# A change to a kernel

A Trainium2 kernel in raw Bass. Each change is traced through the code before it is run; then its result is given, and at the end why.

## The inputs

From the reference program:

~~~python
D_MODEL = 1024
BATCH = 1
SEQ = 256
DEPTH = 2
DEC_BATCH = 8
DEC_SEQ = 8
PAST_LEN = 2048
PAGE_SIZE = 128
HEAD_DIM = 64
ROT_DIM = HEAD_DIM // 4
ROPE_THETA = 500000.0
DIL_PAIRS = ((128, 1), (512, 4), (2048, 16))
N_GROUPS_A = 3
HEADS_PER_GROUP_A = 4
A_OUT = HEADS_PER_GROUP_A * HEAD_DIM
N_HEADS_B = 8
N_KV_B = 2
GQA_B = N_HEADS_B // N_KV_B
WINDOW_B = 128
B_Q = N_HEADS_B * HEAD_DIM
B_KV = N_KV_B * HEAD_DIM
IN_COLS = N_GROUPS_A * 3 * A_OUT + B_Q + 2 * B_KV + 2 * D_MODEL
D_FF = ((8 * D_MODEL // 3 + 127) // 128) * 128
BLK = 128
NORM_EPS = 1e-6
NEG = -1e30
SCALE = HEAD_DIM ** -0.5
kernel_name = "hybrid_dilated_sinkgqa_macaron_decode_step"
_drawn_inputs = setup_inputs
def setup_inputs(seed: int = 0) -> dict:
    key = jax.random.key(seed)
    ks = iter(jax.random.split(key, 24))
    f32 = jnp.float32
    def nrm(shape, scale):
        return jax.random.normal(next(ks), shape, f32) * scale
    def gain(shape):
        return 1.0 + 0.05 * jax.random.normal(next(ks), shape, f32)
    inp = {}
    inp["x_prompt"] = nrm((BATCH, SEQ, D_MODEL), 1.0)
    inp["x_sample"] = nrm((DEC_BATCH, DEC_SEQ, D_MODEL), 1.0)
    inp["cache_a1"] = nrm((DEPTH, DEC_BATCH, min(DIL_PAIRS[0][0], PAST_LEN), 2, HEADS_PER_GROUP_A, HEAD_DIM), 1.0)
    inp["cache_a2"] = nrm((DEPTH, DEC_BATCH, min(DIL_PAIRS[1][0], PAST_LEN), 2, HEADS_PER_GROUP_A, HEAD_DIM), 1.0)
    inp["cache_a3"] = nrm((DEPTH, DEC_BATCH, min(DIL_PAIRS[2][0], PAST_LEN), 2, HEADS_PER_GROUP_A, HEAD_DIM), 1.0)
    inp["cache_b"] = nrm((DEPTH, DEC_BATCH, min(WINDOW_B, PAST_LEN), 2, N_KV_B, HEAD_DIM), 1.0)
    inp["norm_ffn1"] = gain((DEPTH, D_MODEL))
    inp["ffn1_gate"] = nrm((DEPTH, D_MODEL, D_FF), D_MODEL ** -0.5)
    inp["ffn1_up"] = nrm((DEPTH, D_MODEL, D_FF), D_MODEL ** -0.5)
    inp["ffn1_down"] = nrm((DEPTH, D_FF, D_MODEL), D_FF ** -0.5)
    inp["norm_mix"] = gain((DEPTH, D_MODEL))
    inp["w_in"] = nrm((DEPTH, D_MODEL, IN_COLS), D_MODEL ** -0.5)
    inp["sinks"] = nrm((DEPTH, N_HEADS_B), 0.5)
    inp["w_branch_a"] = nrm((DEPTH, A_OUT, D_MODEL), A_OUT ** -0.5)
    inp["w_branch_b"] = nrm((DEPTH, B_Q, D_MODEL), B_Q ** -0.5)
    inp["w_out"] = nrm((DEPTH, D_MODEL, D_MODEL), D_MODEL ** -0.5)
    inp["norm_ffn2"] = gain((DEPTH, D_MODEL))
    inp["ffn2_gate"] = nrm((DEPTH, D_MODEL, D_FF), D_MODEL ** -0.5)
    inp["ffn2_up"] = nrm((DEPTH, D_MODEL, D_FF), D_MODEL ** -0.5)
    inp["ffn2_down"] = nrm((DEPTH, D_FF, D_MODEL), D_FF ** -0.5)
    inp["norm_final"] = gain((D_MODEL,))
    return inp
def setup_inputs(seed=0):
    import zlib
    import numpy as np
    out = dict(_drawn_inputs(seed))
    spreads = {}
    factors = {'sinks': 8.0}
    for name, (base, spread) in spreads.items():
        noise = np.random.default_rng([zlib.crc32(name.encode()), seed]).standard_normal(out[name].shape)
        drawn = base * np.exp(spread * noise) if base else spread * noise
        out[name] = __import__('jax').numpy.asarray(drawn.astype(out[name].dtype))
    for name, factor in factors.items():
        out[name] = (out[name] * factor).astype(out[name].dtype)
    return out
~~~

## The kernel

This version passes the check below. Parts that the changes do not touch are left out, as marked.

~~~python
from contextlib import ExitStack
import numpy as np
import concourse.bass as bass
from concourse import mybir
F32 = mybir.dt.float32
F32R = mybir.dt.float32r
ALU = mybir.AluOpType
ACT = mybir.ActivationFunctionType
P = 128
DEPTH = 2
D = 1024
SEQ = 256
NB, NT = 8, 8
TOK = SEQ + NB * NT
HD = 64
KD = D // P
F = ((8 * D // 3 + 127) // 128) * 128
KF = F // P
DILS = ((128, 1), (512, 4), (2048, 16))
NG = len(DILS)
# ... lines 21 to 23 left out
HALF = 32
CT = 13
# ... lines 26 to 37 left out
START_UNITS = (0, 2, 5, 7)
XPARTS = 4
R_GU, R_DN = (0, 68), (44, 112)
# ... lines 41 to 48 stand in the diff
K_UNITS = [u for u in KV_UNITS if COLS[u][0] == "k"]
QK_UNITS = [u for u, c in enumerate(COLS) if c[0] in "qk"]
G_UNITS = [u for u, c in enumerate(COLS) if c[0] in ("ga", "gb")]
def qk_slot(kind, g, c):
    if g == 3:
        return 0 if kind == "k" else 1 + c
# ... lines 55 to 63 stand in the diff
KV_RING = 3
N_KV = 1 + 4 * CT
K_FULL = (0, CT, CT + 1)
N_QM = CT + 2
def mixer_steps():
    steps, unit_at, tile_at = [], [0], [1]
    def unit(with_tile=False):
        u = unit_at[0]
        if u == N_IN:
# ... lines 73 to 135 stand in the diff
    steps.append(("Y", SA0 + 1))
    unit()
    steps += [("X", SA0 + 1), ("W", SA0 + 1)]
    while unit_at[0] < N_IN:
# ... lines 140 to 148 stand in the diff
        if kind == "U":
# ... lines 150 to 156 stand in the diff
C_MB = C_MA + NG * SEQ
C_SA = C_MB + SEQ
N_SA = NG * (P + HALF)
C_SB = C_SA + N_SA
N_SB = P + HALF
C_ID = C_SB + N_SB
N_C = C_ID + P
def constants():
    c = np.zeros((P, N_C), np.float32)
    rot = HD // 4
    half = rot // 2
# ... lines 168 to 190 left out
    b = (np.arange(P) // NT % 4)[:, None]
    c[:, C_SB:C_SB + P] = np.where(r > t, 0, NEG)
    c[:, C_SB + P:C_SB + N_SB] = np.where((nb == b) & (s <= t), 0, NEG)
# ... lines 194 to 199 stand in the diff
BK_DN = 4
BK_WO = 5
BK_BR = ((0, 1), (3, 4))
def build(nc, a):
    ctx = ExitStack()
    with ctx:
        def sb(name, shape, dt=F32, where=ctx):
            return where.enter_context(nc.sbuf_tensor(name, shape, dt))
        def sem(name):
            return ctx.enter_context(nc.semaphore(name))
# ... lines 210 to 230 left out
        gate = sb("gate", [P, 2 * KD, TOK])
        ohi = sb("ohi", [P, BR_TILES, TOK], F32R)
        olo = sb("olo", [P, BR_TILES, TOK], F32R)
        with ExitStack() as att:
            kvc = sb("kvc", [P, KV_RING, NB * P], F32, att)
            vb = sb("vb", [P, NB, P], F32, att)
            qk = sb("qk", [P, 17, TOK], F32, att)
            vtok = sb("vtok", [P, 2, 7 * P], F32, att)
            vnew = sb("vnew", [HALF, 2, 7 * P], F32, att)
            kst = sb("kst", [P, 2, 4 * P], F32, att)
            qm_mem = sb("qm_mem", [P, 2 * 4 * CT * HALF], F32, att)
            e = sb("e", [P, 2, NG * SEQ], F32, att)
            pts = sb("pts", [P, 2, NG * SEQ], F32, att)
            ptn = sb("ptn", [HALF, 2, NG * P], F32, att)
            sts = sb("sts", [P, 4 * P], F32, att)
            osb = sb("osb", [P, 2 * P], F32, att)
            t1 = sb("t1", [P, 2, TOK], F32, att)
# ... lines 248 to 263 left out
        ps = ctx.enter_context(nc.psum_tensor("ps", [P, 8, 512], F32))
        passed = sem("passed")
        x_in = [sem(f"x_in{n}") for n in range(XPARTS)]
# ... lines 267 to 288 left out
        t1_done = sem("t1_done")
        shuf_done = sem("shuf_done")
        shs_done = sem("shs_done")
        rope_done = sem("rope_done")
        qm_zero = sem("qm_zero")
        qm_done = sem("qm_done")
        pm_zero = sem("pm_zero")
        kvt_done = sem("kvt_done")
        kvtok_done = sem("kvtok_done")
        kst_out = [sem(f"kst_out{s}") for s in range(2)]
        v_out = sem("v_out")
        gexp_done = sem("gexp_done")
        gadd_done = sem("gadd_done")
        gate_ready = sem("gate_ready")
        vb_in = sem("vb_in")
        kvc_in = [sem(f"kvc_in{s}") for s in range(KV_RING)]
        kvc_used = sem("kvc_used")
        sts_done = sem("sts_done")
# ... lines 307 to 315 left out
        s_pts = sem("s_pts")
# ... lines 317 to 324 left out
        y_done = sem("y_done")
        copy_out = sem("copy_out")
        y_out = sem("y_out")
        block = ctx.enter_context(nc.Block())
        ident = const[:, C_ID:C_ID + P]
        def at(v):
            return bass.ds(v, 1)
        def plain(eng):
            eng.sem_inc(passed, 1)
        def segments(i):
            kind, _, t = ITEMS[i]
# ... lines 336 to 345 left out
        def out_halves(half, hh, o):
            r = slice(HD * hh, HD * (hh + 1))
            s0 = SEQ + HALF * half
# ... lines 349 to 354 stand in the diff
                eng.wait_ge(s_new, L * 2 + m - SA0 + 1)
            elif m >= 0:
                eng.wait_ge(s_pv, L * NI + OUT_ORDER.index(m) + 1)
        def score_number(n):
            return n if n < SA0 else n - 2
        def kvc_wait(eng, L, n):
            s = n % KV_RING
            per_layer = (N_KV - s + KV_RING - 1) // KV_RING
            eng.wait_ge(kvc_in[s], (L * per_layer + n // KV_RING + 1) * 16)
# ... lines 364 to 366 left out
        def _(sp):
# ... lines 368 to 381 left out
            def ffn_loads(L, f):
# ... lines 383 to 392 left out
                first = 1 - f
# ... lines 394 to 397 left out
                with sp.Fori(0, KD // 2) as i:
                    for o in range(2):
# ... lines 400 to 403 left out
                        rows = slice(o * P // 2, (o + 1) * P // 2)
# ... lines 405 to 411 left out
            def store_kv(L, n):
                kind, g, c = COLS[KV_UNITS[n]]
                name = ("a1", "a2", "a3", "b")[g]
                kv = 0 if kind == "k" else 1
                heads = P * c
                sp.wait_ge(kvtok_done, L * 14 + n + 1)
                if kind == "k":
                    nk = K_UNITS.index(KV_UNITS[n])
                    src, new, done = kst[:, nk % 2, 0:2 * P], kst[0:HALF, nk % 2, 2 * P:4 * P], kst_out[nk % 2]
                    src = src.rearrange("p (t f) -> p t f", t=2)
                    new = new.rearrange("p (t f) -> p t f", t=2)
                else:
                    src, new, done = (v[:, :, v_slot(g, c) * P:(v_slot(g, c) + 1) * P] for v in (vtok, vnew)), None, v_out
                    src, new = tuple(src)
                t0 = 0 if g in (1, 2) else 1
                dst = a[f"new_{name}_prompt"].rearrange("l n (t p) v h d -> l p (n t) v (h d)", p=P)
                dst = dst[at(L), :, :, kv, heads:heads + P].rearrange("l p t f -> (l p) t f")
                sp.dma_start(dst, src[:, t0:2, :]).then_inc(done, 16)
                dst = a[f"new_{name}_sample"]
                w = dst.shape[2]
                dst = dst[:, :, w - NT:w, :, :, :].rearrange("l b t v h d -> l b t v (h d)")
                for half in range(2):
                    to = dst[at(L), 4 * half:4 * half + 4, :, kv, heads:heads + P].rearrange("l b t f -> (l b) t f")
                    sp.dma_start(to, new[:, half, :]).then_inc(done, 16)
            def mixer_loads(L):
                w_in, w_br, w_out = a["w_in"], a["w_branch"], a["w_out"]
                for v in range(N_IN + 2 * KD):
                    if v < N_IN:
                        load_at(L, U_IN, 0, 0, v, one(w_in[at(L * N_IN + v), :, :]), UT)
                    elif v < N_IN + KD:
# ... lines 442 to 448 stand in the diff
                        if KV_PLACE[n] == v:
                            if n == 0:
                                src = a["kcache_b"][at(L), :, :]
                            elif n <= 2 * CT:
                                src = kpre[at(L * 2 * CT + n - 1), :, :]
                            else:
                                src = vpre[at(L * 2 * CT + n - 1 - 2 * CT), :, :]
                            if n >= KV_RING:
                                sp.wait_ge(kvc_used, L * N_KV + n - KV_RING + 1)
                            sp.dma_start(kvc[:, n % KV_RING, :], one(src)).then_inc(kvc_in[n % KV_RING], 16)
# ... lines 459 to 461 left out
                    if 14 <= v < 22:
                        name, rows = ("a1", "b")[v % 2], slice((v - 14) // 2 * P // 4, ((v - 14) // 2 + 1) * P // 4)
                        src = a[f"cache_{name}"][:, :, NT:, :, :, :].rearrange(
                            "l b w v h d -> l b (w v h d)").rearrange("l b (k n) -> l k b n", k=P)
                        to = a[f"new_{name}_sample"][:, :, :P - NT, :, :, :].rearrange(
                            "l b w v h d -> l b (w v h d)").rearrange("l b (k n) -> l k b n", k=P)
                        sp.dma_start(to[at(L), rows, :, :].rearrange("l k b n -> (l k) b n"),
                                     src[at(L), rows, :, :].rearrange("l k b n -> (l k) b n")).then_inc(copy_out, 16)
                sp.wait_ge(v_out, (L + 1) * (7 * 48))
                plain(sp)
                sp.wait_ge(kst_out[0], (L + 1) * (4 * 48))
                plain(sp)
                sp.wait_ge(kst_out[1], (L + 1) * (3 * 48))
                plain(sp)
            def vpre_b(L):
                return a["vcache_b"][at(L), :, :, :].rearrange("l p b f -> (l p) b f")
            sp.dma_start(gains[:, :, :], a["gains"]).then_inc(gains_in, 16)
            for n in range(XPARTS):
                m = slice(n * KD // XPARTS, (n + 1) * KD // XPARTS)
                sp.dma_start(x[:, m, :], a["x"][:, m, :]).then_inc(x_in[n], 16)
                w = (a["ffn1_gate"], a["ffn1_up"])[n % 2]
                sp.dma_start(raw[:, n, :], w[n // 2, :, :]).then_inc(raw_in[n], 16)
            sp.dma_start(const[:, :], a["const"]).then_inc(const_in, 16)
            sp.dma_start(sinks[:, :, :], a["sinks"]).then_inc(const_in, 16)
            with sp.Fori(0, DEPTH) as L:
# ... lines 487 to 495 stand in the diff
            sp.wait_ge(kst_out[1], DEPTH * 3 * 48)
        @block.tensor
        def _(pe):
            def product(out, slot, tile, hi, lo, first, last):
                w0, w1 = (w[:, slot, tile * P:(tile + 1) * P] for w in (whi, wlo))
                pe.matmul(out, w0, hi, start=first, stop=False)
# ... lines 502 to 551 left out
            def mixer_products(L):
                def scores(i):
# ... lines 554 to 564 left out
                    elif kind == "A":
                        pe.wait_ge(rope_done, L * 17 + 17)
# ... lines 567 to 573 left out
                    else:
                        pe.wait_ge(sts_done, L * 2 + 1)
                        new = slice(SEQ + HALF * h, SEQ + HALF * (h + 1))
# ... lines 577 to 583 left out
                def transposes(i):
                    kind, h, t = ITEMS[i]
# ... lines 586 to 593 stand in the diff
                            mm = pe.transpose(ps[:, BK_T + n // 4, n % 4 * P:(n % 4 + 1) * P],
                                              eb[:, n * P:(n + 1) * P], ident)
                    else:
                        for n in range(2 if kind == "SB" else NG):
# ... lines 598 to 604 stand in the diff
                    pe.wait_ge(s_pts, L * NI + i + 1)
                    if kind != "SA" and i >= 1:
                        pe.wait_ge(s_olo, L * NI + OUT_ORDER.index(i))
# ... lines 608 to 615 stand in the diff
                                               pb[:, n * P:(n + 1) * P], start=kt == 0, stop=kt == t)
                        mm.then_inc(s_pv, 1)
                    elif kind == "A":
                        pe.wait_ge(kvtok_done, L * 14 + 14)
# ... lines 620 to 627 left out
                    elif kind == "SB":
                        pe.wait_ge(vb_in, L * 16 + 16)
                        for j in range(2):
# ... lines 631 to 633 left out
                            for b in range(4):
                                cols = pb[:, j * P:(j + 1) * P].rearrange("p (c n) -> p c n", c=4)[:, :, NT * b:NT * (b + 1)]
                                to = ps[r, BK_O, 0:P].rearrange("p (c n) -> p c n", c=4)[:, :, NT * b:NT * (b + 1)]
                                mm = pe.matmul(to, vb[:, 4 * h + b, r], cols, start=False, stop=b == 3)
# ... lines 638 to 643 stand in the diff
                                mm = pe.matmul(ps[HALF * b:HALF * (b + 1), BK_KV, 2 * P * h:2 * P * (h + 1)],
                                               nb[:, g * P + HALF * b:g * P + HALF * (b + 1)],
                                               vnew[:, h, v_slot(g, 0) * P:(v_slot(g, 0) + 2) * P],
                                               start=g == 0 and h == 0, stop=False, skip_group_check=True)
                        mm.then_inc(s_new, 1)
                def cached_keys(n):
                    half, i = divmod(n - 1, CT)
                    g = 0 if i == 0 else 1 if i < 5 else 2
                    def q(b, j, c):
                        return qm[:, b, j, 2 * NT * c:2 * NT * c + HALF]
# ... lines 654 to 662 stand in the diff
                        for gn in range(NG):
                            for c in range(2):
# ... lines 665 to 676 left out
                def cached_values(n):
                    half, i = divmod(n - 1 - 2 * CT, CT)
# ... lines 679 to 687 left out
                def output_rows(i):
                    pe.wait_ge(osb_done, L * 2 + ITEMS[i][1] + 1)
                    pe.wait_ge(s_olo, L * NI + OUT_ORDER.index(i))
                    for c in range(2):
                        mm = pe.transpose(ps[:, BK_O, c * P:(c + 1) * P], osb[:, c * P:(c + 1) * P], ident)
# ... lines 693 to 699 stand in the diff
                            to = ps[:, BK_T + j, b // 4 * P:(b // 4 + 1) * P].rearrange("p (c n) -> p c n", c=4)
                            mm = pe.matmul(to[:, :, NT * (b % 4):NT * (b % 4 + 1)], kvc[r, 0, b * P:(b + 1) * P],
                                           qk[r, 1:5, SEQ + NT * b:SEQ + NT * (b + 1)], start=True, stop=True)
                    mm.then_inc(kvc_used, 1)
                def token_rows(u):
                    n = KV_UNITS.index(u)
                    if COLS[u][0] == "k":
                        src = qk[:, qk_slot(*COLS[u]), :]
                        pe.wait_ge(rope_done, L * 17 + QK_UNITS.index(u) + 1)
                    else:
                        src = t1[:, u % 2, :]
# ... lines 711 to 720 stand in the diff
                        first_units(L, U_IN, L * 3 + 1, lambda s: ps[:, s, 0:TOK])
                    elif kind == "U" and n > 1:
# ... lines 723 to 783 left out
        def _(act):
# ... lines 785 to 826 left out
            def mixer_act(L):
                act.wait_ge(const_in, 32)
                for kind, n in STEPS:
                    if kind == "U":
# ... lines 831 to 833 left out
                        if n >= 2:
                            act.wait_ge(t1_done, L * N_IN + n - 1)
                            if n - 2 in QK_UNITS:
                                act.wait_ge(shuf_done, L * 17 + QK_UNITS.index(n - 2) + 1)
                        nc.scalar.activation(zs[:, n % 2, :], ps[:, n % 2, 0:TOK], ACT.Copy).then_inc(zs_done, 1)
                        round_unit(L, U_IN + 4, 0, 0, n, UT if n + 4 < N_IN else BR_TILES)
                    elif kind == "R":
                        g, c = COLS[n][1:]
                        act.wait_ge(kvt_done, L * 14 + KV_UNITS.index(n) + 1)
                        if COLS[n][0] == "k":
                            nk = K_UNITS.index(n)
                            if nk >= 2:
# ... lines 846 to 860 stand in the diff
                        act.wait_ge(t1_done, L * N_IN + n + 1)
                        nc.scalar.activation(gate[:, k, :], t1[:, n % 2, :], ACT.Exp, scale=-1.0).then_inc(gexp_done, 1)
                    elif kind == "S":
                        what, h, t = ITEMS[n]
                        w, segs = segments(n)
                        act.wait_ge(s_masked, L * NI + n + 1)
                        for j in range(segs):
# ... lines 868 to 876 left out
                    elif kind == "T":
                        what, h, t = ITEMS[n]
                        act.wait_ge(s_pt, L * NI + n + 1)
                        wait_slot_used(act, L, n)
                        if what in ("A", "B"):
                            w = (NG if what == "A" else 2) * (t + 1) * P
                        else:
# ... lines 884 to 890 stand in the diff
                                       (HALF, ((CT * HALF, 4), (4, 2 * 4), (HALF + 1, 4))),
                                       (5 * HALF, ((CT * HALF, 4), (NT, 4), (HALF + 1, NT))))
# ... lines 893 to 898 left out
                            mm.then_inc(s_pts, 1)
                        else:
                            flat = ps[:, BK_T:BK_T + 2, :].rearrange("p b n -> p (b n)")
                            nc.scalar.activation(pts[:, n % 2, 0:w], flat[:, 0:w], ACT.Copy).then_inc(s_pts, 1)
                    elif kind == "E":
                        if n == 0:
                            act.wait_ge(kvc_used, L * N_KV + 1)
                            nc.scalar.activation(stb[:, :, :], ps[:, BK_T:BK_T + 2, 0:2 * P], ACT.Copy)\
                                .then_inc(sts_done, 1)
                        else:
                            act.wait_ge(kvc_used, L * N_KV + 1 + CT)
                            act.wait_ge(s_scores, L * NSC + 10)
                            nc.scalar.activation(sts[:, 0:N_SA], ps[:, BK_KV, 0:N_SA], ACT.Copy)\
                                .then_inc(sts_done, 1)
# ... lines 913 to 946 left out
        def _(dve):
# ... lines 948 to 974 left out
            def ffn_vec(L, f):
                def gate_up(i, first, tiles):
                    if first:
                        invert(L * 3 + 2 * f)
                    for s in range(4):
# ... lines 980 to 982 left out
                        nc.vector.tensor_tensor((gate_s, up_s)[s % 2][:, s // 2, :], ps[:, s, 0:TOK], rinv[:, :],
                                                ALU.mult).then_inc(taken, 1)
# ... lines 985 to 1000 left out
                with dve.Fori(0, KD // 2 - 1) as i:
                    down(i, "same")
# ... lines 1003 to 1008 stand in the diff
                    if kind == "U":
                        if n == 0:
# ... lines 1011 to 1015 left out
                        if n in QK_UNITS:
                            k = QK_UNITS.index(n)
                            dve.wait_ge(zs_done, L * N_IN + n + 1)
                            if k >= 1:
                                dve.wait_ge(rope_done, L * 17 + k)
# ... lines 1021 to 1025 left out
                            nc.vector.tensor_tensor(sh[:, :], sh[:, :], sinr[:, :], ALU.mult).then_inc(shs_done, 1)
                            dve.wait_ge(shs_done, L * 17 + k + 1)
                            dve.wait_ge(t1_done, L * N_IN + n + 1)
                            nc.vector.tensor_tensor(qk[:, qk_slot(*COLS[n]), :], t1[:, b, :], sh[:, :], ALU.add)\
                                .then_inc(rope_done, 1)
                        rest_unit(L, U_IN + 4, 0, 0, n, UT if n + 4 < N_IN else BR_TILES)
# ... lines 1032 to 1038 stand in the diff
                        step_b, step_j = N_QM * 6 * NT, 6 * NT
                        for c in range(2):
                            for hh in range(2):
                                r = slice(HD * hh, HD * (hh + 1))
                                f0 = 4 * NT * c + NT * hh
                                to = qm[r, :, :, :].rearrange("p b j n -> p (b j n)")
                                for g in range(NG):
                                    src = qk[r, qk_slot("q", g, c), new]
                                    nc.vector.tensor_copy(qm[r, :, K_FULL[g], f0:f0 + NT],
                                                          src.rearrange("p (b n) -> p b n", b=4))
                                src = qk[r, qk_slot("q", 1, c), new].rearrange("p (b k n) -> p b k n", b=4, k=2)
                                nc.vector.tensor_copy(
                                    strided(to, step_j + f0, ((step_b, 4), (4, 2), (step_j + 1, 4))), src)
                                src = qk[r, qk_slot("q", 2, c), new].rearrange("p (b n) -> p b n", b=4)
                                mm = nc.vector.tensor_copy(
# ... lines 1054 to 1064 stand in the diff
                        if what != "SA":
                            dve.wait_ge(s_scores, L * NSC + score_number(n) + 1)
                        elif h == 0:
                            dve.wait_ge(sts_done, L * 2 + 2)
                        else:
                            dve.wait_ge(kvc_used, L * N_KV + 1 + 2 * CT)
                        if n >= 2:
                            dve.wait_ge(s_pt, L * NI + n - 1)
                        plain(dve)
                        flat = ps[:, BK_S:BK_S + 2, :].rearrange("p b n -> p (b n)")
                        for j in range(segs):
                            to = e[:, b, j * w:(j + 1) * w]
                            src = ps[:, BK_S + j, 0:w] if segs == 2 else flat[:, 0:w]
                            if what == "B":
                                mask = const[:, C_MB + SEQ - w:C_MB + SEQ]
                            elif what == "A":
                                mask = const[:, C_MA:C_MA + NG * SEQ].rearrange("p (g k) -> p g k", g=NG)
                                mask = mask[:, :, SEQ - w // NG:SEQ]
                                to, src = (v.rearrange("p (g k) -> p g k", g=NG) for v in (to, src))
# ... lines 1084 to 1086 left out
                            if what == "SA":
                                src = sts[:, 0:w] if h == 0 else ps[:, BK_KV, 0:w]
# ... lines 1089 to 1108 left out
                    elif kind == "W":
                        dve.wait_ge(s_ohi, L * NI + OUT_ORDER.index(n) + 1)
# ... lines 1111 to 1119 left out
                for m in range(KD):
                    ba, bb = BK_BR[m % 2]
                    dve.wait_ge(unit_used, L * NU + U_BR + m + RING + 1)
                    dve.wait_ge(gate_ready, L * 16 + 2 * m + 2)
                    if m >= 2:
                        dve.wait_ge(mlo_done, L * KD + m - 1)
                    nc.vector.tensor_tensor(ma[:, m % 2, :], ps[:, ba, 0:TOK], gate[:, 2 * m, :], ALU.mult)
# ... lines 1127 to 1132 stand in the diff
                    scale_x(L * 3 + 2, m, m % 2)
                    rest_unit(L, U_WO + 4, 0, 0, m, UT)
                    rest_x(L * 3 + 2, m, m % 2)
# ... lines 1136 to 1144 left out
            for m in range(KD):
                if m + 1 < KD:
                    dve.wait_ge(x_in[(m + 1) * XPARTS // KD], 16)
# ... lines 1148 to 1167 left out
        def _(pool):
# ... lines 1169 to 1197 left out
            def mixer_pool(L):
# ... lines 1199 to 1202 left out
                for kind, n in STEPS:
                    if kind == "K" and n == 2 * CT:
                        pool.wait_ge(kvc_used, L * N_KV + 1 + 2 * CT)
# ... lines 1206 to 1209 left out
                    what, g, c = COLS[n]
                    pool.wait_ge(zs_done, L * N_IN + n + 1)
                    if n >= 2:
                        before = COLS[n - 2][0]
                        if n - 2 in QK_UNITS:
                            pool.wait_ge(rope_done, L * 17 + QK_UNITS.index(n - 2) + 1)
                        elif before == "v":
                            pool.wait_ge(kvt_done, L * 14 + KV_UNITS.index(n - 2) + 1)
                        else:
                            pool.wait_ge(gexp_done, L * 16 + G_UNITS.index(n - 2) + 1)
                    by = cosr if what in "qk" else rinv
                    nc.gpsimd.tensor_tensor(t1[:, n % 2, :], zs[:, n % 2, :], by[:, :], ALU.mult).then_inc(t1_done, 1)
                norm = L * 3 + 2
                for m in range(KD):
                    pool.wait_ge(taken, L * NR + R_BR + m + RING + 1)
                    nc.gpsimd.tensor_tensor(ma[:, m % 2, :], ma[:, m % 2, :], mb[:, m % 2, :], ALU.add)\
# ... lines 1226 to 1234 left out
            for m in range(KD):
                pool.wait_ge(x_in[m * XPARTS // KD], 16)
# ... lines 1237 to 1256 left out
    rows = np.repeat(s.reshape(DEPTH, 2, 4), HALF, axis=2)
# ... lines 1258 to 1267 left out
    parts = {("k", 3): w[:, :, ag + 512:ag + 640], ("v", 3): w[:, :, ag + 640:ag + 768], ("q", 3): bq,
             ("ga", 0): w[:, :, ag + 768:ag + 768 + D], ("gb", 0): w[:, :, ag + 768 + D:]}
# ... lines 1270 to 1276 left out
    tiles = [i["cache_a1"]] + [i["cache_a2"][:, :, r::4] for r in range(4)] + [i["cache_a3"][:, :, r::16] for r in range(8)]
    kv = np.stack(tiles, axis=2).reshape(DEPTH, NB, CT, P, 2, 2, P)
    kv = kv.reshape(DEPTH, 2, 4, CT, P, 2, 2, P)
# ... lines 1280 to 1304 left out
~~~

## The check

Each version is built for the chip and then run in the instruction-level simulator with its race detector on. The run must end, and the outputs must be finite and agree with the reference within bounds. A version can fail by a data race, a semaphore race, a deadlock, NaN or inf, wrong values, a read of memory that it has not written, or a refusal by the build. The simulator fills memory that was never written with NaN and refuses most reads of bytes that still belong to an earlier tile.

## Change 1, to the kernel above

~~~diff
--- before.py
+++ after.py
@@ -41,8 +41,8 @@
 R_BR, R_WO = 52, 60
 NR = 120
 COLS = [("k", 3, 0), ("v", 3, 0)] + [("q", 3, c) for c in range(4)]
-for _g in range(NG):
-    COLS += [(_k, _g, _c) for _k in "qkv" for _c in range(2)]
+COLS += [("q", _g, _c) for _g in range(NG) for _c in range(2)]
+COLS += [(_k, _g, _c) for _g in range(NG) for _k in "kv" for _c in range(2)]
 COLS += [(_k, 0, _m) for _m in range(KD) for _k in ("ga", "gb")]
 assert len(COLS) == N_IN
 KV_UNITS = [u for u, c in enumerate(COLS) if c[0] in "kv"]
@@ -55,9 +55,10 @@
     return (5 if kind == "q" else 11) + 2 * g + c
 def v_slot(g, c):
     return 6 if g == 3 else 2 * g + c
+A_FIRST = 3
 ITEMS = [("B", c, t) for c in range(4) for t in range(2)] + [("SB", h, 0) for h in range(2)]
-ITEMS += [("A", h, t) for h in range(2) for t in range(2)] + [("SA", h, 0) for h in range(2)]
-ITEMS += [("A", h, t) for h in range(2, 4) for t in range(2)]
+_A = [("A", h, t) for h in range(4) for t in range(2)]
+ITEMS += _A[:A_FIRST] + [("SA", h, 0) for h in range(2)] + _A[A_FIRST:]
 NI = len(ITEMS)
 SA0 = ITEMS.index(("SA", 0, 0))
 NSC = NI - 2
@@ -73,63 +74,61 @@
             return
         unit_at[0] += 1
         steps.append(("U", u))
-        if with_tile:
+        if with_tile and tile_at[0] < N_KV:
             INNER[u] = tile_at[0]
             tile()
         rows(u - 2)
         if u - 1 in G_UNITS:
             steps.append(("G", u - 1))
     def rows(u):
-        if u in KV_UNITS:
+        if u in KV_UNITS and ("R", u) not in steps:
             steps.append(("R", u))
     def tile():
         n = tile_at[0]
-        if steps[-2:] == [("O", p - 2), ("W", p - 2)] and ("Q", 1) in steps[-4:]:
+        if n == N_KV or n == CT + 1 and ("Q", 1) in steps[-5:]:
             return
-        if n < N_KV:
-            tile_at[0] += 1
-            steps.append(("K" if n <= 2 * CT else "V", n))
-            if n == CT:
-                steps.extend([("E", 1), ("Q", 1)])
-            if n == 3 * CT:
-                steps.append(("Y", SA0))
+        tile_at[0] += 1
+        steps.append(("K" if n <= 2 * CT else "V", n))
+        if n == CT:
+            steps.extend([("E", 1), ("Q", 1)])
+        if n == 3 * CT:
+            steps.append(("Y", SA0))
     for _ in range(7):
         unit()
+    steps += [("KB", 0), ("E", 0)]
     for p in range(NI + 2):
-        if p == 10:
-            while unit_at[0] < 25:
-                unit()
+        if p == 3:
             steps.append(("Q", 0))
-        tiles = 10 <= p <= SA0 or p >= SA0 + 2
         if p == SA0 + 1:
             while tile_at[0] <= 2 * CT:
                 tile()
+        places = TILE_PLACES[BEAT_TILES[p]]
+        evacuated = ("Y", SA0) in steps
         if p < NI:
             steps.append(("S", p))
-        if p == 10:
-            rows(unit_at[0] - 1)
         if 1 <= p <= NI:
             steps.append(("N", p - 1))
-        if tiles and p not in (10, SA0 + 2):
+        if "a" in places:
             tile()
-        unit(tiles and p not in (10, SA0 + 2))
+        unit("b" in places)
+        if "c" in places:
+            tile()
         if p < 7:
-            unit()
-        if tiles and p != SA0 + 2:
-            tile()
+            unit("d" in places)
+        if p == 9:
+            while unit_at[0] < 25:
+                unit()
         if 1 <= p <= NI:
             steps.append(("T", p - 1))
-        if p == 6:
-            steps += [("KB", 0), ("E", 0)]
-        if tiles and p not in (10, SA0 + 2):
+        if "e" in places:
             tile()
         if 2 <= p:
             steps.append(("O", p - 2))
             if ITEMS[p - 2][0] != "SA":
                 steps.append(("W", p - 2))
-        if tiles:
+        if "f" in places:
             tile()
-        if ("Y", SA0) in steps[:-1] and ("X", SA0) not in steps:
+        if evacuated and ("X", SA0) not in steps:
             steps += [("X", SA0), ("W", SA0)]
     while tile_at[0] < N_KV:
         tile()
@@ -140,9 +139,13 @@
         unit()
     steps.append(("G", N_IN - 1))
     return steps
+BEAT_TILES = [0] * 3 + [1, 2, 2, 2, 2, 2, 1] + [4, 5, 4, 3, 0] + [1, 4, 4, 4, 4, 4, 4]
+TILE_PLACES = {0: "", 1: "f", 2: "ce", 3: "cef", 4: "bcef", 5: "abcef"}
 INNER = {}
 STEPS = mixer_steps()
 OUT_ORDER = [n for _k, n in STEPS if _k == "W"]
+def before(kind, step):
+    return sum(k == kind for k, _ in STEPS[:STEPS.index(step)])
 def cache_load_places():
     at, last = {}, 0
     for kind, n in STEPS:
@@ -150,7 +153,7 @@
             last = n
         if kind in ("KB", "K", "V"):
             at[n] = last - (n in INNER.values())
-    return [12, 14, 15] + [min(at[n - KV_RING] + 7, 55) for n in range(KV_RING, N_KV)]
+    return [8, 9, 10] + [min(at[n - KV_RING] + 7, 55) for n in range(KV_RING, N_KV)]
 KV_PLACE = cache_load_places()
 C_COS, C_SIN = 0, TOK
 C_MA = 2 * TOK
@@ -194,6 +197,7 @@
     c[:, C_ID:C_ID + P] = np.eye(P, dtype=np.float32)
     return c
 BK_KV = 2
+BK_ROWS = 6
 BK_S = 3
 BK_T = 5
 BK_O = 7
@@ -349,6 +353,9 @@
             src = ps[r, BK_O, 0:2 * (P + 2 * NT)].rearrange("p (c n) -> p c n", c=2)[:, :, 0:P]
             src = src.rearrange("p c (b x) -> p c b x", b=4)[:, :, :, NT * hh:NT * (hh + 1)]
             return o[r, 0:2, s0:s0 + HALF].rearrange("p c (b n) -> p c b n", b=4), src
+        def new_place(kind, n, count):
+            first = 2 + n if kind == "SB" else n
+            return BK_T + (kind == "SA"), slice(first * P, (first + count) * P)
         def wait_slot_used(eng, L, n):
             m = n - 2
             if m >= 0 and ITEMS[m][0] == "SA":
@@ -442,7 +449,7 @@
                         load_at(L, U_IN, 0, 0, v, one(w_br[at(L * KD + v - N_IN), :, :]), BR_TILES)
                     else:
                         load_at(L, U_IN, 0, 0, v, one(w_out[at(L * KD + v - N_IN - KD), :, :]), UT)
-                    if v == 12:
+                    if v == 8:
                         sp.wait_ge(unit_used, L * NU + RING + U_IN)
                         sp.dma_start(vb[:, :, :], vpre_b(L)).then_inc(vb_in, 16)
                     for n in range(N_KV):
@@ -487,9 +494,11 @@
                 ffn_loads(L, 0)
                 mixer_loads(L)
                 ffn_loads(L, 1)
-            sp.wait_ge(y_done, KD)
-            sp.dma_start(a["y"], x[:, :, :]).then_inc(y_out, 16)
-            sp.wait_ge(y_out, 16)
+            for n in range(XPARTS):
+                m = slice(n * KD // XPARTS, (n + 1) * KD // XPARTS)
+                sp.wait_ge(y_done, m.stop)
+                sp.dma_start(a["y"][:, m, :], x[:, m, :]).then_inc(y_out, 16)
+            sp.wait_ge(y_out, 16 * XPARTS)
             sp.wait_ge(copy_out, 16 * DEPTH * (4 * 2 * NB + 2 * KD + 4 * 2))
             sp.wait_ge(v_out, DEPTH * 7 * 48)
             sp.wait_ge(kst_out[0], DEPTH * 4 * 48)
@@ -586,8 +595,10 @@
                     pe.wait_ge(s_norm, L * NI + i + 1)
                     if i >= 1:
                         pe.wait_ge(s_pts, L * NI + i)
-                    if i == 6:
+                    if before("KB", ("T", i)) and not (i and before("KB", ("T", i - 1))):
                         pe.wait_ge(sts_done, L * 2 + 1)
+                    if kind in ("A", "SA"):
+                        pe.wait_ge(kvtok_done, L * 14 + before("R", ("T", i)))
                     eb = e[:, i % 2, :]
                     if kind in ("A", "B"):
                         for n in range((NG if kind == "A" else 2) * (t + 1)):
@@ -598,7 +609,7 @@
                             o = n * N_SB if kind == "SB" else n * P
                             on = n * N_SB + P if kind == "SB" else NG * P + n * HALF
                             pe.transpose(ps[:, BK_T, n * P:(n + 1) * P], eb[:, o:o + P], ident)
-                            mm = pe.transpose(ps[0:HALF, BK_T + 1, n * P:(n + 1) * P], eb[:, on:on + HALF], ident)
+                            mm = pe.transpose(ps[0:HALF, *new_place(kind, n, 1)], eb[:, on:on + HALF], ident)
                     mm.then_inc(s_pt, 1)
                 def values(i):
                     kind, h, t = ITEMS[i]
@@ -608,8 +619,8 @@
                     pb, nb = pts[:, i % 2, :], ptn[:, i % 2, :]
                     if kind == "B":
                         pe.wait_ge(kvtok_done, L * 14 + 2)
-                        for j in range(2):
-                            for kt in range(t + 1):
+                        for kt in range(t + 1):
+                            for j in range(2):
                                 n = j * (t + 1) + kt
                                 mm = pe.matmul(ps[HD * j:HD * (j + 1), BK_O, 0:P],
                                                vtok[:, kt, 6 * P + HD * j:6 * P + HD * (j + 1)],
@@ -638,6 +649,7 @@
                         mm.then_inc(s_pv, 1)
                     else:
                         pe.wait_ge(s_masked, L * NI + SA0 + 2)
+                        pe.wait_ge(kvtok_done, L * 14 + 14)
                         plain(pe)
                         for g in range(NG):
                             for b in range(4):
@@ -654,9 +666,10 @@
                     kvc_wait(pe, L, n)
                     if i == 0:
                         pe.wait_ge(qm_done, L * 2 + half + 1)
-                        if half == 0:
-                            pe.wait_ge(kvtok_done, L * 14 + 14)
-                        else:
+                    if i == CT - 1 and half == 0:
+                        pe.wait_ge(rope_done, L * 17 + 17)
+                    if i == 0:
+                        if half == 1:
                             pe.wait_ge(sts_done, L * 2 + 2)
                     new = slice(SEQ + HALF * half, SEQ + HALF * (half + 1))
                     if i == CT - 1:
@@ -693,7 +706,8 @@
                     mm.then_inc(s_pv, 1)
                 def cached_b():
                     kvc_wait(pe, L, 0)
-                    pe.wait_ge(s_pts, L * NI + 6)
+                    pe.wait_ge(s_pts, L * NI + before("T", ("KB", 0)))
+                    pe.wait_ge(kvtok_done, L * 14 + before("R", ("KB", 0)))
                     for j in range(2):
                         r = slice(HD * j, HD * (j + 1))
                         for b in range(NB):
@@ -711,10 +725,12 @@
                         pe.wait_ge(t1_done, L * N_IN + u + 1)
                     if n >= 1:
                         pe.wait_ge(kvtok_done, L * 14 + n)
-                    pe.transpose(ps[:, BK_KV, 0:P], src[:, 0:P], ident)
-                    pe.transpose(ps[:, BK_KV, P:2 * P], src[:, P:2 * P], ident)
-                    pe.transpose(ps[0:HALF, BK_KV, 2 * P:3 * P], src[:, SEQ:SEQ + HALF], ident)
-                    pe.transpose(ps[0:HALF, BK_KV, 3 * P:4 * P], src[:, SEQ + HALF:TOK], ident).then_inc(kvt_done, 1)
+                    if before("KB", ("R", u)):
+                        pe.wait_ge(sts_done, L * 2 + 1)
+                    pe.transpose(ps[:, BK_ROWS, 0:P], src[:, 0:P], ident)
+                    pe.transpose(ps[:, BK_ROWS, P:2 * P], src[:, P:2 * P], ident)
+                    pe.transpose(ps[0:HALF, BK_ROWS, 2 * P:3 * P], src[:, SEQ:SEQ + HALF], ident)
+                    pe.transpose(ps[0:HALF, BK_ROWS, 3 * P:4 * P], src[:, SEQ + HALF:TOK], ident).then_inc(kvt_done, 1)
                 pe.wait_ge(const_in, 32)
                 for kind, n in STEPS:
                     if kind == "U" and n == 0:
@@ -846,15 +862,15 @@
                                 tot = (4 * 48, 3 * 48)[nk % 2]
                                 act.wait_ge(kst_out[nk % 2], L * tot + 48 * (nk // 2))
                             to, new = kst[:, nk % 2, 0:2 * P], kst[0:HALF, nk % 2, 2 * P:4 * P]
-                            nc.scalar.activation(to, ps[:, BK_KV, 0:2 * P], ACT.Copy)
-                            nc.scalar.activation(new, ps[0:HALF, BK_KV, 2 * P:4 * P], ACT.Copy)\
+                            nc.scalar.activation(to, ps[:, BK_ROWS, 0:2 * P], ACT.Copy)
+                            nc.scalar.activation(new, ps[0:HALF, BK_ROWS, 2 * P:4 * P], ACT.Copy)\
                                 .then_inc(kvtok_done, 1)
                         else:
                             v0 = v_slot(g, c) * P
                             nc.scalar.activation(vtok[:, :, v0:v0 + P],
-                                                 ps[:, BK_KV, 0:2 * P].rearrange("p (t f) -> p t f", t=2), ACT.Copy)
+                                                 ps[:, BK_ROWS, 0:2 * P].rearrange("p (t f) -> p t f", t=2), ACT.Copy)
                             nc.scalar.activation(vnew[:, :, v0:v0 + P],
-                                                 ps[0:HALF, BK_KV, 2 * P:4 * P].rearrange("p (t f) -> p t f", t=2),
+                                                 ps[0:HALF, BK_ROWS, 2 * P:4 * P].rearrange("p (t f) -> p t f", t=2),
                                                  ACT.Copy).then_inc(kvtok_done, 1)
                     elif kind == "G":
                         k = G_UNITS.index(n)
@@ -884,7 +900,8 @@
                             w = (NG if what == "SA" else 2) * P
                             if what == "SA" and h == 0:
                                 act.wait_ge(pm_zero, L + 1)
-                            nc.scalar.activation(ptn[:, n % 2, 0:w], ps[0:HALF, BK_T + 1, 0:w], ACT.Copy)
+                            nc.scalar.activation(ptn[:, n % 2, 0:w], ps[0:HALF, *new_place(what, 0, w // P)],
+                                                 ACT.Copy)
                         if what == "SA":
                             src = ps[:, BK_T, :]
                             by_tile = ((0, ((CT * HALF, 4), (1, HALF))),
@@ -1003,6 +1020,11 @@
                 down(KD // 2 - 1, "next")
             def mixer_vec(L):
                 dve.wait_ge(const_in, 32)
+                def finish_gate(k):
+                    dve.wait_ge(gexp_done, L * 16 + k + 1)
+                    nc.vector.tensor_scalar_add(gate[:, k, :], gate[:, k, :], 1.0).then_inc(gadd_done, 1)
+                    dve.wait_ge(gadd_done, L * 16 + k + 1)
+                    nc.vector.reciprocal(gate[:, k, :], gate[:, k, :]).then_inc(gate_ready, 1)
                 shuffle = [p + 8 if p < 8 else p - 8 if p < 16 else p for p in range(32)]
                 for kind, n in STEPS:
                     b = n % 2
@@ -1032,7 +1054,7 @@
                     elif kind == "Q":
                         dve.wait_ge(qm_zero, L + 1)
                         if n == 0:
-                            dve.wait_ge(rope_done, L * 17 + 17)
+                            dve.wait_ge(rope_done, L * 17 + 11)
                         else:
                             dve.wait_ge(kvc_used, L * N_KV + 1 + CT)
                         new = slice(SEQ + HALF * n, SEQ + HALF * (n + 1))
@@ -1054,11 +1076,8 @@
                                     strided(to, 5 * step_j + f0, ((step_b, 4), (step_j + 1, NT))), src)
                         mm.then_inc(qm_done, 1)
                     elif kind == "G":
-                        k = G_UNITS.index(n)
-                        dve.wait_ge(gexp_done, L * 16 + k + 1)
-                        nc.vector.tensor_scalar_add(gate[:, k, :], gate[:, k, :], 1.0).then_inc(gadd_done, 1)
-                        dve.wait_ge(gadd_done, L * 16 + k + 1)
-                        nc.vector.reciprocal(gate[:, k, :], gate[:, k, :]).then_inc(gate_ready, 1)
+                        if G_UNITS.index(n) < 14:
+                            finish_gate(G_UNITS.index(n))
                     elif kind == "S":
                         what, h, t = ITEMS[n]
                         w, segs = segments(n)
@@ -1127,6 +1146,8 @@
                     nc.vector.tensor_tensor(mb[:, m % 2, :], ps[:, bb, 0:TOK], gate[:, 2 * m + 1, :], ALU.mult)\
                         .then_inc(taken, 1)
                     rest_unit(L, U_BR + 4, 0, 0, m, BR_TILES if m < 4 else UT)
+                    if m in (2, 4):
+                        finish_gate(13 + m // 2)
                 for m in range(KD):
                     dve.wait_ge(unit_used, L * NU + U_WO + m + RING + 1)
                     add_to_x(L, BK_WO + m % 2, m, R_WO + m, 1.0)
~~~

### Trace

1. Hunks in order.
 - `COLS`: all A-group q units come first, then k,v per group.
 - `ITEMS`: `A_FIRST = 3`, so SA0 moves from 14 to 13.
 - `mixer_steps`: KB/E0 move before all beats, Q0 moves to p=3, and tiles are placed by `BEAT_TILES`.
 - `before`, and `KV_PLACE` start [8, 9, 10].
 - `BK_ROWS = 6`: token rows leave bank 2.
 - `new_place`: SB new rows go to bank 5, SA new rows to bank 6.
 - `vb` load at v=8.
 - `y` is stored in four parts.
 - PE transposes: `sts_done` and `kvtok_done` waits.
 - B values loop order is swapped.
 - SA values gain `kvtok_done` 14.
 - `cached_keys`: `rope_done` 17 at the last half-0 tile.
 - `cached_b`: `s_pts` and `kvtok_done` waits.
 - `token_rows`: bank 6 and `sts_done`.
 - ACT reads bank 6.
 - DVE: Q0 waits rope 11, and gates 14 and 15 are finished later.

2. Unit numbering. Units: 0 k3, 1 v3, 2..5 q3, 6..11 A q, 12..23 k,v, 24..39 gates. `QK_UNITS` begins 0,2,3,4,5,6..11, so rope counts are k3=1, q3=2..5, A q=6..11. The `rope_done` 11 wait in Q0 therefore covers every q. Units 7..12 are issued in beats 0..2 and Q0 comes at p=3, after DVE's own U11. `K_UNITS` is 0,12,13,16,17,20,21: four even slots and three odd, matching the 4*48 and 3*48 totals.

3. Step list by hand. The prefix is U0,U1,U2,R0,U3,R1,U4,U5,U6,KB,E0. Tiles: p=3 gives K1, p=4..8 give K2..K11, p=9 gives K12. Unit 24 is reached at p=9. At p=10, U25 holds K13 inside it, followed by E1,Q1,R23,G24. The `steps[-5:]` guard then skips places c and e, and K14 lands at f. p=11 gives K15..K19, p=12 K20..K23, p=13 K24..K26. At p=14 `tile_at` is 27, so the `while` loop does not spin. V27 falls at p=15, V28..V51 at p=16..21, and V52 follows. `BEAT_TILES` has 3+7+5+7=22 entries, equal to NI+2.

4. Could bank 6 collide between rows and transposes? Within `STEPS`, besides the rows, bank 6 is used by KB, by A transposes with t=1, and by SA new rows. The last row step is R23, at p=10. The first A transpose with t=1 is item 11, at p=12, and it waits `kvtok_done` 14 through `before("R", ...)`. B transposes reach at most four tiles, which is bank 5. SB uses bank 5 columns 0:256 plus 256:512. Rows after KB wait `sts_done` 1, and R0,R1 before KB are covered by its wait for `kvtok_done` 2. Bank 6 is ordered.

5. Does bank 2 hold? Half-0 keys run K1..K13. E1 waits `kvc_used` 14 and `s_scores` 10, which covers the SB scores, items 8 and 9. K14 waits `sts_done` 2 before rewriting the bank. S14 waits `kvc_used` 27, and SA values wait `s_masked` SA0+2. K13 reads new A keys and now waits `rope_done` 17, produced at U21, before U25. That order closes.

6. Output order: 0..12,15,16,17,13,18,19,14. Item 17 waits for `s_pv` with index 15+1=16, which is the 16th completion. The value wait for item 18 has index 17, after W13. No cycle appears.

7. SP order. Tile 0 loads at v=8 and tile 3 at at[0]+7=13, after `kvc_used` 1. Later places do not decrease: K12 gives 24, K13 inside U25 gives 24, K14 gives 25. Seven units of lead match the former rule. The helpers' waits are left out, but no printed wait forms a cycle.

8. B values: with t=1 the order is kt0 j0, kt0 j1, kt1 j0, kt1 j1. j=0 writes partitions 0:64 and j=1 writes 64:128. The Trainium skill's PSUM page says `first_mm` clears bits only over the quadrants written, so the j=1 start leaves j=0's bits set. The last matmul still carries the increment, and matmuls complete in order. Numerically it is sound.

9. `cached_b` reads `kvc[r, 0, ...]` as weights and `qk[r, 1:5, SEQ + NT * b:...]` as the moving operand. Slots 1..4 come from `return 0 if kind == "k" else 1 + c`, so they are q3 units 2..5. DVE writes them with `qk[:, qk_slot(*COLS[n]), :] ... .then_inc(rope_done, 1)`. The read therefore needs `rope_done` L*17+5. Which wait gives it?

10. Before the change, `s_pts` L*NI+6 gave it, since six B items had been scored from rotated q. Now `before("T", ("KB", 0))` is 0, so the wait is `s_pts` L*NI, met at layer start. `kvtok_done` L*14+2 covers R0 and R1. R0 waits `rope_done` 1, and R1 is a v unit waiting `t1_done` 2. ACT performs R1 before its U4 copy, so that count says nothing of units 3..5. `kvc_wait` for tile 0 concerns a DMA placed at v=8 that is not held by any q3 rotation.

11. Does preceding U6 on PE close it? U6's low weights come from `rest_unit(L, U_IN + 4, 0, 0, n)` at n=2, which DVE issues after unit 2's rotation; units 3, 4 and 5 come later. Bank reuse for U6 needs at most the `zs` copy of unit 4. ACT's U4 copy waits `t1_done` 3 and the shuffle of unit 2. None of these reaches `rope_done` 5. Unit 5's rotation still needs ACT copy, Pool multiply and DVE steps after its product, while PE may finish U6 and enter KB. The rotated q of units 3..5 are unordered with this read. S0, whose scores use the rotated q, comes after KB in `STEPS`, so it cannot help. The dispatch line for KB is left out; the body of `cached_b` is fully printed.

12. Remaining places. Gates 14 and 15 are finished at m=2 and m=4. m=7 waits `gate_ready` 16, supplied at m=4, and m=6 waits 14. `finish_gate(13 + m // 2)` gives 14 and 15. The `y` parts wait `y_done` 2,4,6,8 and total 64. Both close.

13. Weighing: banks 2 and 6, the tile list, the gates and the output order hold. The early KB lost the transitive wait that ordered DVE's rotated q before PE's read of `qk` slots 1:5. By timing the values may well be present, since U6 takes a while, but nothing orders them, which a race detector reports from layer 0 on. The forecast is a data race on `qk` between DVE and PE in `cached_b`.

Verdict before the run: it fails with a data race (chance of passing: 12 in 100).

### Result

The version failed with a data race.

~~~text
RaceCondition: Single-core race (core 0)
READ(qk) without proper synchronization with prior op WRITE(qk) which is DVE instruction #182, but this READ is only synchronized with DVE instructions through #179.
Prior Instruction I-8213 : DVE TensorTensor wait:S[t1_done]>=R[DVE_tmp_8201] out=[dt.float32@qk_set+640:[[5440, 128], [1, 320]]] in=[dt.float32@t1_set+320:[[640, 128], [1, 320]], dt.float32@sq_set:[[320, 128], [1, 320]]] op=AluOpType.add  update:S[rope_done]++1
Current Instruction I-2807 :  PE Matmult wait:S[kvtok_done]>=R[PE_tmp_2804] out=[dt.float32@ps_set+2560:[[4096, 128], [32, 4], [1, 8]]] in=[dt.float32@qk_set+576:[[5440, 64], [320, 4], [1, 8]], dt.float32@kvc_set:[[3072, 64], [1, 128]]] start_tensor_calc=True stop_tensor_calc=True tile_size=(64, 128) tile_position=(0, 0) 
Prior Instruction Traceback:
  File 
~~~

## Trying a fix

Steps 9 to 11 and 13 already found it: the read at `qk_set+576` is `cached_b`'s q operand from slot 1, striding over four slots; the write at +640 is slot 2, unit 3's rotation. The repair is a `rope_done` wait through unit 5, count 5.

~~~diff
--- before.py
+++ after.py
@@ -709,4 +709,5 @@
                     pe.wait_ge(s_pts, L * NI + before("T", ("KB", 0)))
                     pe.wait_ge(kvtok_done, L * 14 + before("R", ("KB", 0)))
+                    pe.wait_ge(rope_done, L * 17 + 5)
                     for j in range(2):
                         r = slice(HD * j, HD * (j + 1))
~~~

The fifth `rope_done` of a layer belongs to unit 5, the last q3 tile, so all four slots are ordered before the read. DVE, ACT and Pool reach that rotation from U5, which precedes KB in `STEPS`, so the printed waits form no cycle. The early stop hid everything later: the moved banks, the new load places and left-out waits may still hold another race or a deadlock. Chance of passing: 77 in 100.

The patched version passed the check.

The run confirms that the count of 5 closes the race and that nothing behind it fails the check; the patched version was not run on a chip. The patch cures the fault: PE waits for exactly the q rotations that `cached_b` reads. Its wait holds KB, and the PE steps queued behind it, until those rotations are done, and KB keeps its early place. The moved banks and load places passed together, so no hunk is proven alone.

## Why change 1 failed

The Trainium skill's architecture overview gives the deciding rule: engines run in parallel and synchronize only through semaphores. Before the change KB came after T5, and R8, a k unit, stood earlier on PE with `pe.wait_ge(rope_done, L * 17 + QK_UNITS.index(u) + 1)`, there count 8, which covered all four slots. A chip could read stale or half-written q, so harm is possible, though no chip run shows it.

The trace in hindsight. Steps 9 to 11 decided it, and the message bears out step 11's "units 3, 4 and 5 come later".

A detail beside step 6: item 17 reuses the slot of item 15, whose place in `OUT_ORDER` is 13, so its T step waits for `s_pv` 14. The 16th completion is what item 17's own W step waits for, and what item 19's T step waits for, through item 17. The order itself and the absence of a cycle there are unaffected. Step 10's reason, "six B items had been scored from rotated q", does not by itself show slot 4's cover: items 0 to 5 have c = 0, 1, 2 only.

The recounts hold: tiles K1 to V52, output order, 22 beats, and gates 14 and 15.

Step 11 says S0's scores use rotated q, but the B score lines are left out, as is the KB dispatch. The failing run stopped too early to test what steps 4 and 5 say of banks 6 and 2. The patched version passed with both in their new use, which agrees with those steps.

To carry over. When a step moves earlier in a shared schedule, evaluate every wait that is computed from its position (here `s_pts` came to 0 within the layer), then check that each buffer the step reads or writes is still ordered against the other engines' accesses, by its own wait or through other waits, since cover that came only from steps it now precedes is gone.
